# A change to a kernel

A Trainium2 kernel in Tile. Each change is traced through the code before it is run; then its result is given, and at the end why.

## The inputs

From the reference program:

~~~python
D_MODEL = 1024
BATCH = 1
SEQ = 1024
DEPTH = 2
CHUNK = 64
N_MIXERS = 2
N_S5 = (DEPTH + 1) // 2
N_GLA = DEPTH // 2
S5_GROUP = 16
S5_GROUPS = D_MODEL // S5_GROUP
S5_STATE = 64
DT_MIN = 1e-3
DT_MAX = 1e-1
GLA_HEADS = 4
GLA_QK = D_MODEL // 2
GLA_DK = GLA_QK // GLA_HEADS
GLA_DV = D_MODEL // GLA_HEADS
GLA_GATE_RANK = 16
GLA_GATE_TAU = 16.0
GLA_IN = 2 * GLA_QK + D_MODEL + GLA_GATE_RANK + D_MODEL
D_FF = 4 * D_MODEL
EPS = 1e-6
kernel_name = "chunk_causal_s5_gla_hybrid"
~~~

The reference program's inputs, by name, type and shape:

~~~text
x: float32 [1, 1024, 1024]
c: float32 [1, 1024]
w_ada: float32 [2, 1024, 6144]
b_ada: float32 [2, 6144]
norm_mix: float32 [2, 1024]
norm_mlp: float32 [2, 1024]
s5_a_re: float32 [1, 64, 64]
s5_a_im: float32 [1, 64, 64]
s5_log_dt: float32 [1, 64]
s5_b_re: float32 [1, 64, 64, 16]
s5_b_im: float32 [1, 64, 64, 16]
s5_c_re: float32 [1, 64, 16, 64]
s5_c_im: float32 [1, 64, 16, 64]
s5_d: float32 [1, 1024]
s5_w_glu: float32 [1, 1024, 2048]
gla_w_in: float32 [1, 1024, 3088]
gla_w_gate2: float32 [1, 16, 512]
gla_b_gate: float32 [1, 512]
gla_g_norm: float32 [1, 1024]
gla_w_out: float32 [1, 1024, 1024]
w_ff1: float32 [2, 1024, 4096]
w_ff2: float32 [2, 4096, 1024]
norm_final: float32 [1024]
~~~

## The kernel

This version passes the check below.

~~~python
import math
from contextlib import ExitStack
import concourse.bass as bass
import concourse.tile as tile
from concourse import mybir
from concourse.masks import make_identity
from concourse._compat import with_exitstack
F32 = mybir.dt.float32
F32R = mybir.dt.float32r
I32 = mybir.dt.int32
AF = mybir.ActivationFunctionType
ALU = mybir.AluOpType
PSUM = bass.MemoryType.PSUM
DRAM = bass.MemoryType.DRAM
P = 128
L = 1024
D = 1024
KT = D // P
NT = L // P
FF = 4096
TAU = 8
NWA = 5
WCOL = 1056
MAGIC = 12582912.0
EPS = 1e-6
PI = math.pi
TWO_PI = 6.283185
def _split12(v):
    m, e = math.frexp(v)
    return math.ldexp(round(math.ldexp(m, 12)), e - 12)
INV2PI = 1.0 / (2.0 * PI)
INV_A = _split12(INV2PI)
INV_B = _split12(INV2PI - INV_A)
INV_C = INV2PI - INV_A - INV_B
@with_exitstack
def trunk_kernel(ctx, tc, x, c, w_ada, b_ada, norm_mix, norm_mlp, s5_a_re, s5_a_im, s5_log_dt, s5_b_re, s5_b_im,
                 s5_c_re, s5_c_im, s5_d, s5_w_glu, gla_w_in, gla_w_gate2, gla_b_gate, gla_g_norm, gla_w_out,
                 w_ff1, w_ff2, norm_final, out, stop=None):
    nc = tc.nc
    V, S, G, T = nc.vector, nc.scalar, nc.gpsimd, nc.tensor
    cp = ctx.enter_context(tc.tile_pool(name="cp", bufs=1))
    dp = ctx.enter_context(tc.tile_pool(name="dp", bufs=1, space=DRAM))
    ps = ctx.enter_context(tc.tile_pool(name="ps", bufs=1, space=PSUM))
    wp = ctx.enter_context(tc.tile_pool(name="wp", bufs=1))
    def tt(out, a, b, op, e=None):
        (e or V).tensor_tensor(out=out, in0=a, in1=b, op=op)
    def stt(out, a, s, b, op0, op1):
        V.scalar_tensor_tensor(out=out, in0=a, scalar=s, in1=b, op0=op0, op1=op1)
    def ts(out, a, s1, op0, s2=None, op1=None, e=None):
        kw = {} if op1 is None else {"op1": op1}
        (e or V).tensor_scalar(out=out, in0=a, scalar1=s1, scalar2=s2, op0=op0, **kw)
    def act(out, a, f, **kw):
        S.activation(out=out, in_=a, func=f, **kw)
    def f32(ap):
        return ap.bitcast(F32)
    def bank(tag="mm"):
        return ps.tile([P, 512], F32, tag=tag, name=tag, bufs={"mm": 6, "tp": 2}[tag])
    def stg():
        return wp.tile([P, WCOL], F32, tag="stg", name="stg", bufs=3)
    def stage(src, view=None):
        t = stg()[:, :1024]
        nc.sync.dma_start(out=t if view is None else view(t), in_=src)
        return t
    wcount = [0]
    WB = [4]
    wcount = [0]
    WB = [4]
    def wsplit(src, view=None, n=1024, scale=None):
        if src is None:
            s = stg()
            for v, p in view:
                nc.sync.dma_start(out=v(s[:, :n]), in_=p)
            view = None
        else:
            s = stage(src, view)
        if scale is not None:
            tt(s, s, scale, ALU.mult)
        i = wcount[0] % (NWA + WB[0])
        wcount[0] += 1
        pool, nb = (pools["ww"], NWA) if i < NWA else (pools["mp"], WB[0])
        h = pool.tile([P, WCOL], F32R, tag="wh", name="wh", bufs=nb)
        l = pool.tile([P, WCOL], F32R, tag="wl", name="wl", bufs=nb)
        act(h[:, :n], s[:, :n], AF.Copy)
        tt(l[:, :n], s[:, :n], f32(h[:, :n]), ALU.subtract)
        return (h, l) if view is None else (view(h[:, :n]), view(l[:, :n]))
    def wk():
        return wp.tile([P, 1024], F32, tag="wk", name="wk", bufs=3)
    def row(src, tag="row", bufs=3):
        t = pools["ww"].tile([P, 1024], F32, tag=tag, name="row", bufs=bufs)
        nc.sync.dma_start(out=t, in_=src.to_broadcast([P, 1024]))
        return t
    ident = cp.tile([P, P], F32, name="ident")
    make_identity(nc, ident)
    def const(v, name):
        t = cp.tile([P, 1], F32, name=name)
        G.memset(t, v)
        return t
    k_half = cp.tile([P, 8], F32, name="k_half")
    G.memset(k_half, -0.5)
    k_pi2 = const(PI / 2, "k_pi2")
    def rstd_of(ss, n, r=None):
        r = r if r is not None else wp.tile(list(ss.shape), F32, tag="rs", name="rs", bufs=4)
        ts(r, ss, 1.0 / n, ALU.mult, EPS, ALU.add)
        tt(r, r, k_half[:, :ss.shape[1]], ALU.pow, G)
        return r
    def rms(xt, junk):
        ss = wp.tile([P, 1], F32, tag="ss", name="ss", bufs=4)
        act(junk, xt, AF.Square, accum_out=ss)
        return rstd_of(ss, D)
    modr = [[dp.tile([1, D], F32, name=f"mod{i}_{j}") for j in range(6)] for i in range(2)]
    crow = cp.tile([KT, P], F32, name="crow")
    nc.sync.dma_start(out=crow, in_=c.rearrange("o (k p) -> (o k) p", p=P))
    ct_ps = bank("tp")
    T.transpose(ct_ps[:, :KT], crow, ident[:KT, :KT])
    csil = cp.tile([P, KT], F32, name="csil")
    act(csil, ct_ps[:, :KT], AF.Silu)
    csb = cp.tile([P, KT, 32], F32, name="csb")
    V.tensor_copy(out=csb, in_=csil.unsqueeze(2).to_broadcast([P, KT, 32]))
    ones = cp.tile([P, 32], F32, name="ones")
    G.memset(ones, 1.0)
    def ada_dve(l, j):
        acc = pools["ww"].tile([P, 1024], F32, tag="nrow", name="adacc", bufs=1)
        for kt in range(KT):
            w = stage(w_ada[l, kt * P:(kt + 1) * P, 1024 * j:1024 * (j + 1)])
            if kt == 0:
                ts(acc, w, csil[:, 0:1], ALU.mult)
            else:
                stt(acc, w, csil[:, kt:kt + 1], acc, ALU.mult, ALU.add)
        bt = wk()[:32, :]
        nc.sync.dma_start(out=bt, in_=b_ada[l:l + 1, 1024 * j:1024 * (j + 1)].to_broadcast([32, 1024]))
        for q in range(2):
            pst = bank()
            T.matmul(pst[:32, :], ones, acc[:, 512 * q:512 * (q + 1)], start=True, stop=True)
            tt(bt[:, 512 * q:512 * q + 512], pst[:32, :], bt[:, 512 * q:512 * q + 512], ALU.add)
        nc.sync.dma_start(out=modr[l][j], in_=bt[0:1, :])
    def gscale(i, j, norm):
        g = row(modr[i][j])
        n = row(norm, tag="nrow", bufs=1)
        stt(g, g, 1.0, n, ALU.add, ALU.mult)
        return g
    def norm_T(xt, g, sh, evac):
        h = wk()
        r = rms(xt, h)
        stt(h, xt, r, g, ALU.mult, ALU.mult)
        tt(h, h, sh, ALU.add, G)
        for q in range(2):
            pt = bank("tp")
            for k in range(4):
                T.transpose(pt[:, P * k:P * k + P], h[:, P * (4 * q + k):P * (4 * q + k + 1)], ident)
            evac(q, pt.rearrange("p (k t) -> p k t", k=4))
    def hsplit(hd, ld, src):
        act(hd, src, AF.Copy)
        tt(ld, src, f32(hd), ALU.subtract)
    def mm3(pst, ah, al, bh, bl, first, last):
        T.matmul(pst, ah, bh, start=first, stop=False)
        T.matmul(pst, ah, bl, start=False, stop=False)
        T.matmul(pst, al, bh, start=False, stop=last)
    x0 = x[0].rearrange("(c t) d -> c t d", t=TAU)
    def big():
        return wp.tile([P, NT, D], F32, tag="big", name="big", bufs=1)
    xb = big()
    pools = {}
    def openp(name, side):
        pools[name] = tc.alloc_tile_pool(name=name, bufs=1, side=side, reuse_waits="tile")
        return pools[name]
    zp = openp("zp", "right")
    sp = openp("sp", "left")
    spb = openp("spb", "left")
    NG2 = 32
    NB = 3
    NU = 3
    prow = sp.tile([96, P], F32, name="prow")
    nc.sync.dma_start(out=prow[0:32, :], in_=s5_a_re[0].rearrange("(q r) p -> q (r p)", r=2))
    nc.sync.dma_start(out=prow[32:64, :], in_=s5_a_im[0].rearrange("(q r) p -> q (r p)", r=2))
    ldt = sp.tile([96, 2], F32, name="ldt")
    nc.sync.dma_start(out=ldt[64:96, :], in_=s5_log_dt[0:1, :].rearrange("o (q r) -> (o q) r", r=2))
    V.tensor_copy(out=prow[64:96, :].rearrange("q (r p) -> q r p", r=2),
                  in_=ldt[64:96, :].unsqueeze(2).to_broadcast([32, 2, 64]))
    drow = sp.tile([8, P], F32, name="drow")
    nc.sync.dma_start(out=drow, in_=s5_d[0:1, :].rearrange("o (b d) -> (o b) d", d=P))
    Eb = [spb.tile([P, 2, 4, 2, P], F32, name=f"Eb{i}") for i in range(NB)]
    bcs = []
    for i, (sb, sc) in enumerate(((s5_b_re, s5_c_re), (s5_b_im, s5_c_im))):
        e = Eb[i].rearrange("p a q r k -> p (a q r k)")
        cv = e[32:64, :].rearrange("q (h r p) -> q h r p", r=2, h=16)
        bcs.append((e[0:32, :].rearrange("q (x h) -> q h x", h=16), cv.rearrange("q h r p -> q h (r p)")))
        nc.sync.dma_start(out=e[0:32, :], in_=sb[0].rearrange("(q r) p h -> q (r p h)", r=2))
        for r in range(2):
            nc.sync.dma_start(out=cv[:, :, r, :], in_=sc[0].rearrange("(q r) h p -> q r h p", r=2)[:, r])
    arow = sp.tile([24, P], F32, name="arow")
    nc.sync.dma_start(out=arow[0:16, :], in_=b_ada[0:1, 0:2048].rearrange("o (b d) -> (o b) d", d=P))
    nc.sync.dma_start(out=arow[16:24, :], in_=norm_mix[0:1, :].rearrange("o (b d) -> (o b) d", d=P))
    ada_w = {}
    for kt in range(KT):
        for hf in range(2):
            n = 2 * kt + hf
            if n < 3:
                w = stg()[:, :1024]
            elif n < 12:
                w = zp.tile([P, 1024], F32, tag="pz", name="wada", bufs=9)
            elif n == 15:
                w = spb.tile([P, 2, 4, P], F32, tag="LBT", name="LBT", bufs=NB).rearrange("p i q k -> p (i q k)")
            else:
                w = spb.tile([P, 8, P], F32, tag="U", name="U", bufs=NU).rearrange("p g k -> p (g k)")
            nc.sync.dma_start(out=w, in_=w_ada[0, kt * P:(kt + 1) * P, 1024 * hf:1024 * (hf + 1)])
            ada_w[kt, hf] = w
        nc.sync.dma_start(out=xb[:, 7 - kt, :], in_=x0[:, kt, :])
    pt = bank("tp")
    T.transpose(pt[:, :96], prow, ident[:96, :96])
    par = sp.tile([P, 3, NG2], F32, name="par")
    act(par, pt[:, :96].rearrange("p (a q) -> p a q", a=3), AF.Copy)
    ar, ai, ld = par[:, 0, :], par[:, 1, :], par[:, 2, :]
    BT = sp.tile([P, NG2, 2, 16], F32, name="BT")
    CT = sp.tile([P, NG2, 2, 16], F32, name="CT")
    for i in range(2):
        for j, dst in enumerate((BT, CT)):
            pt = bank("tp")
            for h in range(16):
                T.transpose(pt[:, 32 * h:32 * h + 32], bcs[i][j][:, h],
                            ident[32 * j:32 * j + 32, 32 * j:32 * j + 32])
            act(dst[:, :, i, :], pt.rearrange("p (h q) -> p q h", h=16), AF.Copy)
    dexp = sp.tile([8, 2, 4, 32], F32, name="dexp")
    G.memset(dexp, 0.0)
    dcol = sp.tile([P, 2, 8], F32, name="dcol")
    pt = bank("tp")
    for r in range(2):
        V.tensor_copy(out=dexp[:, r, :, 0:16], in_=drow.rearrange("b (q r h) -> b q r h", q=4, r=2)[:, :, r, :])
        T.transpose(pt[:, 8 * r:8 * r + 8], dexp[:, r].rearrange("b q x -> b (q x)"), ident[:8, :8])
    act(dcol, pt[:, :16].rearrange("p (r b) -> p r b", r=2), AF.Copy)
    mask = sp.tile([P, 16], F32, name="mask")
    V.tensor_reduce(out=mask, in_=ident.rearrange("k (q x) -> k x q", q=4)[:, 0:16, :], op=ALU.add,
                    axis=mybir.AxisListType.X)
    kd = dp.tile([8, 32, 8, 240], F32, name="kd")
    zpad = sp.tile([32, 1, 112], F32, name="zpad")
    G.memset(zpad, 0.0)
    nc.sync.dma_start(out=kd.rearrange("b x g k -> (b x g) k").rearrange("(p r) k -> p r k", p=32)[:, :, 0:112], in_=zpad.to_broadcast([32, 64, 112]))
    abk = bank()
    for kt in range(KT):
        for i in range(4):
            T.matmul(abk[32 * i:32 * i + 32, :], csb[:, kt, :],
                     ada_w[kt, i // 2][:, 512 * (i % 2):512 * (i % 2) + 512], start=(kt == 0), stop=(kt == KT - 1))
    n_s = [0]
    def small(shape, dt=F32):
        n_s[0] += 1
        return sp.tile(shape, dt, name=f"s{n_s[0]}")
    def rnd(a):
        k = small(list(a.shape))
        ts(k, a, MAGIC, ALU.add)
        ts(k, k, MAGIC, ALU.subtract)
        return k
    def expo(v, shape):
        ts(v, v, -87.0, ALU.max, 88.0, ALU.min)
        n = small(shape)
        ts(n, v, 1.4426950408889634, ALU.mult)
        n = rnd(n)
        r = small(shape)
        stt(r, n, -0.693359375, v, ALU.mult, ALU.add)
        stt(r, n, 2.12194440e-4, r, ALU.mult, ALU.add)
        q = small(shape)
        ts(q, r, 1.0 / 5040, ALU.mult)
        for k in (720.0, 120.0, 24.0, 6.0, 2.0, 1.0):
            stt(q, q, 1.0 / k, r, ALU.add, ALU.mult)
        ts(n, n, 8388608.0, ALU.mult, 1065353216.0, ALU.add)
        ni = small(shape, I32)
        V.tensor_copy(out=ni, in_=n)
        p2 = f32(ni)
        e = small(shape)
        stt(e, q, 1.0, p2, ALU.add, ALU.mult)
        em = small(shape)
        tt(em, q, p2, ALU.mult)
        stt(em, p2, -1.0, em, ALU.add, ALU.add)
        return e, em
    sh1 = [P, NG2]
    dt, _ = expo(ld, sh1)
    vv = small([P, 2, NG2])
    tt(vv[:, 0, :], ar, dt, ALU.mult)
    ts(vv[:, 1, :], vv[:, 0, :], 8.0, ALU.mult)
    ph = small(sh1)
    tt(ph, ai, dt, ALU.mult)
    mags, ems = expo(vv, [P, 2, NG2])
    mag, mag8, em1 = mags[:, 0, :], mags[:, 1, :], ems[:, 0, :]
    pa = small(sh1, F32R)
    V.tensor_copy(out=pa, in_=ph)
    pb = small(sh1)
    tt(pb, ph, f32(pa), ALU.subtract)
    s1 = small(sh1)
    ts(s1, f32(pa), INV_A, ALU.mult)
    k = rnd(s1)
    tt(s1, s1, k, ALU.subtract)
    sm = small(sh1)
    ts(sm, pb, INV_B, ALU.mult)
    stt(sm, f32(pa), INV_C, sm, ALU.mult, ALU.add)
    stt(sm, pb, INV_A, sm, ALU.mult, ALU.add)
    stt(sm, f32(pa), INV_B, sm, ALU.mult, ALU.add)
    thi = small(sh1)
    tt(thi, s1, sm, ALU.add)
    ts(thi, thi, 768.0, ALU.add)
    ts(thi, thi, 768.0, ALU.subtract)
    tlo = small(sh1)
    tt(tlo, s1, thi, ALU.subtract)
    tt(tlo, tlo, sm, ALU.add)
    tsum = small(sh1)
    tt(tsum, thi, tlo, ALU.add)
    sn = small(sh1)
    act(sn, tsum, AF.Sin, scale=PI)
    ta = small(sh1)
    act(ta, tsum, AF.Abs)
    cn = small(sh1)
    act(cn, ta, AF.Sin, scale=-PI, bias=k_pi2)
    s2 = small(sh1)
    stt(s2, sn, 2.0, sn, ALU.mult, ALU.mult)
    sth = small(sh1)
    stt(sth, sn, 2.0, cn, ALU.mult, ALU.mult)
    cth = small(sh1)
    ts(cth, s2, -1.0, ALU.mult, 1.0, ALU.add)
    Lr = small([P, 9, NG2])
    Li = small([P, 9, NG2])
    G.memset(Lr[:, 0, :], 1.0)
    G.memset(Li[:, 0, :], 0.0)
    tt(Lr[:, 1, :], mag, cth, ALU.mult)
    tt(Li[:, 1, :], mag, sth, ALU.mult)
    nr = small(sh1)
    tt(nr, em1, cth, ALU.mult)
    tt(nr, nr, s2, ALU.subtract)
    ni = Li[:, 1, :]
    den = small(sh1)
    t1 = small(sh1)
    tt(den, ar, ar, ALU.mult)
    tt(t1, ai, ai, ALU.mult)
    tt(den, den, t1, ALU.add)
    rden = small(sh1)
    V.reciprocal(out=rden, in_=den)
    fr = small([P, 2, NG2])
    tt(fr[:, 0, :], nr, ar, ALU.mult)
    tt(t1, ni, ai, ALU.mult)
    tt(fr[:, 0, :], fr[:, 0, :], t1, ALU.add)
    tt(fr[:, 1, :], ni, ar, ALU.mult)
    tt(t1, nr, ai, ALU.mult)
    tt(fr[:, 1, :], fr[:, 1, :], t1, ALU.subtract)
    for i in range(2):
        tt(fr[:, i, :], fr[:, i, :], rden, ALU.mult)
    def tmp(tag="tmp"):
        return (spb if tag == "tmp" else sp).tile([P, 512], F32, tag=tag, name=tag, bufs=6 if tag == "tmp" else 3)
    def cmul(orr, oi, a_r, a_i, b_r, b_i, view, e=None, tag="tmp"):
        for o, p, q, op in ((orr, b_r, b_i, ALU.subtract), (oi, b_i, b_r, ALU.add)):
            t0, t1 = view(tmp(tag)), view(tmp(tag))
            tt(t0, a_r, p, ALU.mult, e)
            tt(t1, a_i, q, ALU.mult, e)
            tt(o, t0, t1, op, e)
    for lo, n in ((1, 1), (2, 2), (4, 4)):
        sh = [P, n, NG2]
        cmul(Lr[:, lo + 1:lo + 1 + n, :], Li[:, lo + 1:lo + 1 + n, :],
             Lr[:, lo:lo + 1, :].to_broadcast(sh), Li[:, lo:lo + 1, :].to_broadcast(sh),
             Lr[:, 1:1 + n, :], Li[:, 1:1 + n, :],
             lambda t: t[:, :n * NG2].rearrange("p (a q) -> p a q", a=n))
    Ln = small([P, 8, NG2])
    ts(Ln, Lr[:, 0:8, :], -1.0, ALU.mult)
    BB = sp.tile([P, NG2, 3, 16], F32, name="BB")
    fsh = [P, NG2, 16]
    cmul(BB[:, :, 0, :], BB[:, :, 1, :],
         fr[:, 0, :].unsqueeze(2).to_broadcast(fsh), fr[:, 1, :].unsqueeze(2).to_broadcast(fsh),
         BT[:, :, 0, :], BT[:, :, 1, :], lambda t: t.rearrange("p (q h) -> p q h", h=16))
    G.tensor_copy(out=BB[:, :, 2, :], in_=BB[:, :, 0, :])
    cF = small([P, 16])
    cC = small([P, 8])
    for i in range(16):
        G.memset(cF[:, i:i + 1], 8.0 * i)
    for i in range(8):
        G.memset(cC[:, i:i + 1], 128.0 * i)
    def phases(cc, n):
        sh = [P, NG2, n]
        a = small(sh)
        ccb = cc.unsqueeze(1).to_broadcast(sh)
        tt(a, thi.unsqueeze(2).to_broadcast(sh), ccb, ALU.mult)
        k = tmp()[:, :NG2 * n].rearrange("p (q n) -> p q n", n=n)
        ts(k, a, MAGIC, ALU.add)
        ts(k, k, MAGIC, ALU.subtract)
        tt(a, a, k, ALU.subtract)
        tt(k, tlo.unsqueeze(2).to_broadcast(sh), ccb, ALU.mult)
        tt(a, a, k, ALU.add)
        return a
    aF = phases(cF, 16)
    aC = phases(cC, 8)
    pt = bank("tp")
    T.transpose(pt[:, :24], arow, ident[:24, :24])
    acol = small([P, 24])
    act(acol, pt[:, :24], AF.Copy)
    mask8 = small([P, 8])
    V.tensor_reduce(out=mask8, in_=ident.rearrange("k (g h) -> k g h", g=8), op=ALU.add, axis=mybir.AxisListType.X)
    sel = small([P, 8, 16])
    V.tensor_reduce(out=sel[:, 0, :], in_=ident.rearrange("k (g h) -> k h g", g=8), op=ALU.add,
                    axis=mybir.AxisListType.X)
    V.tensor_copy(out=sel[:, 1:8, :], in_=sel[:, 0:1, :].to_broadcast([P, 7, 16]))
    mrow = tmp()
    act(mrow, abk, AF.Copy)
    pt = bank("tp")
    for k in range(4):
        T.transpose(pt[:, P * k:P * k + P], mrow[:, P * k:P * k + P], ident)
    mc = small([P, 2, 8])
    tt(mc.rearrange("p j (i k) -> p (j i) k", k=4), pt.rearrange("p (k i x) -> p i k x", k=4, x=32)[:, :, :, 0],
       acol[:, 0:16].rearrange("p (i k) -> p i k", k=4), ALU.add)
    stt(mc[:, 1, :], mc[:, 1, :], 1.0, acol[:, 16:24], ALU.add, ALU.mult)
    mx = small([P, 2, 8, 8])
    tt(mx, mc.unsqueeze(2).to_broadcast([P, 2, 8, 8]),
       mask8.unsqueeze(1).unsqueeze(3).to_broadcast([P, 2, 8, 8]), ALU.mult)
    pt = bank("tp")
    T.matmul(pt[:, 0:128], sel.rearrange("p t h -> p (t h)"), mx.rearrange("p i g b -> p (i g b)"), start=True,
             stop=True)
    gs = small([P, 2, 8, 8])
    act(gs.rearrange("p i g b -> p (i g b)"), pt[:, 0:128], AF.Copy)
    ss = small([P, 8])
    for t in range(TAU):
        act(wk(), xb[:, t, :], AF.Square, accum_out=ss[:, t:t + 1])
    rs = rstd_of(ss, D, small([P, 8]))
    for i in range(NB):
        G.memset(Eb[i], 0.0)
    rot = {}
    def rotation(b):
        sh = [P, 4, 8, 16]
        rt = zp.tile([P, 2, 512], F32, tag="pz", name="rot", bufs=9)
        a = tmp()
        a4 = a.rearrange("p (q c f) -> p q c f", q=4, c=8)
        tt(a4, aC[:, 4 * b:4 * b + 4, :].unsqueeze(3).to_broadcast(sh),
           aF[:, 4 * b:4 * b + 4, :].unsqueeze(2).to_broadcast(sh), ALU.add)
        k = tmp()
        ts(k, a, MAGIC, ALU.add)
        ts(k, k, MAGIC, ALU.subtract)
        tt(a, a, k, ALU.subtract)
        act(rt[:, 1, :], a, AF.Sin, scale=TWO_PI)
        act(rt[:, 0, :], a, AF.Abs)
        act(rt[:, 0, :], rt[:, 0, :], AF.Sin, scale=-TWO_PI, bias=k_pi2)
        rot[b] = rt
    zt, UU, LT, TB, XX = {}, {}, {}, {}, {}
    def feed(b):
        un = wk().rearrange("p (g k) -> p g k", g=8)
        tt(un.rearrange("c g (t h) -> c t g h", h=16),
           xb[:, :, P * b:P * b + P].rearrange("c t (g h) -> c t g h", h=16),
           rs.unsqueeze(2).unsqueeze(3).to_broadcast([P, 8, 8, 16]), ALU.mult, G)
        U = spb.tile([P, 8, P], F32, tag="U", name="U", bufs=NU)
        for hf in range(2):
            pt = bank("tp")
            for g in range(4):
                g8 = 4 * hf + g
                T.transpose(pt[:, P * g:P * g + P], un[:, g8, :], ident)
            for g in range(4):
                g8 = 4 * hf + g
                act(U[:, g8, :], pt[:, P * g:P * g + P], AF.Identity,
                    scale=gs[:, 1, g8, b:b + 1], bias=gs[:, 0, g8, b:b + 1])
        UU[b] = U
    def tables(b):
        q0 = 4 * b
        qs = slice(q0, q0 + 4)
        sh = [P, 4, 8, 16]
        E = stg()[:, :1024].rearrange("p (i q k) -> p i q k", i=2, q=4)
        v4 = lambda t: t.rearrange("p (q k h) -> p q k h", q=4, k=8)
        Lq = [t[:, 0:8, qs].rearrange("p k q -> p q k").unsqueeze(3).to_broadcast(sh) for t in (Lr, Li, Ln)]
        Rq = [t[:, 1:9, qs].rearrange("p k q -> p q k").unsqueeze(3).to_broadcast(sh) for t in (Lr, Li)]
        Cq = [CT[:, qs, i, :].unsqueeze(2).to_broadcast(sh) for i in range(2)]
        Bq = [BB[:, qs, i, :].unsqueeze(2).to_broadcast(sh) for i in range(2)]
        t = [tmp() for _ in range(4)]
        for tx, a_, b_ in ((t[0], Cq[0], Lq[0]), (t[1], Cq[1], Lq[1]), (t[2], Cq[1], Lq[2]), (t[3], Cq[0], Lq[1])):
            tt(v4(tx), a_, b_, ALU.mult)
        Ef = E.rearrange("p i q k -> p i (q k)")
        tt(Ef[:, 0, :], t[0], t[1], ALU.subtract, G)
        tt(Ef[:, 1, :], t[2], t[3], ALU.subtract, G)
        eb = Eb[b % NB]
        for r in range(2):
            rr = slice(64 * r, 64 * r + 64)
            act(eb[rr, :, :, r, :], E[rr], AF.Copy)
        LB = stg()[:, :1024].rearrange("p (i q k) -> p i q k", i=2, q=4)
        LBf = LB.rearrange("p i q (k h) -> p i q k h", k=8)
        cmul(LBf[:, 0], LBf[:, 1], Bq[0], Bq[1], Rq[0], Rq[1], v4, G, 'tmpg')
        LBT = spb.tile([P, 2, 4, P], F32, tag="LBT", name="LBT", bufs=NB)
        for i in range(2):
            pt = bank("tp")
            for q in range(4):
                T.transpose(pt[:, P * q:P * q + P], LB[:, i, q, :], ident)
            act(LBT[:, i].rearrange("p q k -> p (q k)"), pt, AF.Copy)
        Kp = bank("tp")
        for q in range(4):
            for i in range(2):
                T.matmul(Kp[32 * q:32 * q + 32, 0:256], BB[:, q0 + q, i:i + 2, :].rearrange("p i h -> p (i h)"),
                         eb[:, i, q].rearrange("p r k -> p (r k)"), start=(i == 0), stop=(i == 1))
        Kv = Kp[:, 0:256].rearrange("p (r k) -> p r k", r=2)
        Ks = sp.tile([P, 2, P], F32, tag="Ks", name="Ks", bufs=2)
        act(Ks[:, :, 16:], Kv[:, :, 16:], AF.Copy)
        for r in range(2):
            stt(Ks[:, r, 0:16], mask, dcol[:, r, b:b + 1], Kv[:, r, 0:16], ALU.mult, ALU.add)
        for r in range(2):
            nc.sync.dma_start(out=kd[b].rearrange("x (q r) k -> r q x k", r=2)[r, :, :, 112:240], in_=Ks[:, r, :])
        Tb = spb.tile([P, 8, P], F32, tag="Tb", name="Tb", bufs=NB)
        k0 = kd[b, 0:16, :, 0:P]
        nc.sync.dma_start(out=Tb, in_=bass.AP(k0.tensor, k0.offset, [[16, TAU]] + [list(v) for v in k0.ap]))
        LT[b], TB[b] = LBT, Tb
    def states(b):
        U, LBT = UU[b], LT[b]
        qs = slice(4 * b, 4 * b + 4)
        Sp = [bank(), bank()]
        for q in range(4):
            for i in range(2):
                for r in range(2):
                    T.matmul(Sp[i][64 * r:64 * r + 64, P * q:P * q + P], LBT[:, i, q, 64 * r:64 * r + 64],
                             U[:, 2 * q + r, :], start=True, stop=True)
        cs_, sn_ = rot[b][:, 0, :], rot[b][:, 1, :]
        W = spb.tile([P, 2, 512], F32, tag="W", name="W", bufs=1)
        t = [tmp() for _ in range(4)]
        tt(t[0], Sp[0], cs_, ALU.mult)
        tt(t[1], Sp[1], sn_, ALU.mult)
        tt(t[2], Sp[1], cs_, ALU.mult)
        tt(t[3], Sp[0], sn_, ALU.mult)
        tt(W[:, 0, :], t[0], t[1], ALU.add)
        tt(W[:, 1, :], t[2], t[3], ALU.subtract)
        R8 = spb.tile([P, 4, P], F32, tag="R8", name="R8", bufs=1)
        act(R8, mag8[:, qs].unsqueeze(2).to_broadcast([P, 4, P]), AF.Copy)
        G.memset(R8[:, :, 0:1], 0.0)
        for i in range(2):
            V.tensor_tensor_scan(out=W[:, i, :], data0=R8.rearrange("p q c -> p (q c)"), data1=W[:, i, :],
                                 initial=0.0, op0=ALU.mult, op1=ALU.add)
        X = spb.tile([P, 2, 4, P], F32, tag="X", name="X", bufs=2)
        G.memset(X[:, :, :, 0:1], 0.0)
        vc = lambda a: a.rearrange("p (q c) -> p q c", q=4)[:, :, 0:127]
        t = [tmp() for _ in range(4)]
        tt(t[0], W[:, 0, :], cs_, ALU.mult)
        tt(t[1], W[:, 1, :], sn_, ALU.mult)
        tt(t[2], W[:, 1, :], cs_, ALU.mult)
        tt(t[3], W[:, 0, :], sn_, ALU.mult)
        tt(X[:, 0, :, 1:], vc(t[0]), vc(t[1]), ALU.subtract)
        tt(X[:, 1, :, 1:], vc(t[2]), vc(t[3]), ALU.add)
        XX[b] = X
    def output(b):
        U, Tb, X, eb = UU[b], TB[b], XX[b], Eb[b % NB]
        Yp = [bank(), bank()]
        for q in range(4):
            y = Yp[q // 2][:, 256 * (q % 2):256 * (q % 2) + 256]
            for r in range(2):
                T.matmul(y[:, P * r:P * r + P], U[:, 2 * q + r, :], Tb[:, 2 * q + r, :],
                         start=(q % 2 == 0 and r == 0), stop=False)
            for i in range(2):
                T.matmul(y, X[:, i, q, :], eb[:, i, q].rearrange("p r k -> p (r k)"), start=False,
                         stop=(q % 2 == 1 and i == 1))
        z = zp.tile([P, 8, P], F32, tag="pz", name="z", bufs=9)
        zv = z.rearrange("c t (m g h) -> c m g t h", m=2, h=16)
        for m in range(2):
            act(zv[:, m], Yp[m].rearrange("c (g t h) -> c g t h", g=4, t=8), AF.Gelu_apprx_tanh)
        zt[b] = z
    feed(0)
    tables(0)
    rotation(0)
    feed(1)
    tables(1)
    for b in range(1, 8):
        rotation(b)
    for b in range(9):
        if b < 8:
            states(b)
        if b > 0:
            output(b - 1)
        if b + 2 < 8:
            feed(b + 2)
            tables(b + 2)
    if stop == "z":
        for b in range(8):
            nc.sync.dma_start(out=out[0].rearrange("(c t) d -> c t d", t=8)[:, :, P * b:P * b + P], in_=zt[b])
        spb.release()
        sp.release()
        zp.release()
        return
    spb.release()
    sp.release()
    openp("ww", "left")
    hp = openp("hp", "left")
    def hT():
        return [[hp.tile([P, 4, KT, P], F32R, tag="hT", name="hT", bufs=4) for _ in range(2)] for _ in range(2)]
    zT = hT()
    def ztrans(t):
        for q in range(2):
            pt = bank("tp")
            for k in range(4):
                T.transpose(pt[:, P * k:P * k + P], zt[4 * q + k][:, t, :], ident)
            hsplit(zT[t // 4][0][:, t % 4, 4 * q:4 * q + 4, :], zT[t // 4][1][:, t % 4, 4 * q:4 * q + 4, :],
                   pt.rearrange("p (k t) -> p k t", k=4))
    def wset(src):
        w = []
        for k2 in range(4):
            w.append(wsplit(src[2 * k2 * P:(2 * k2 + 2) * P].rearrange("(k p) n -> p k n", p=P),
                            lambda a: a.rearrange("p (k n) -> p k n", k=2)))
        return [(w[kt // 2][0][:, kt % 2, :], w[kt // 2][1][:, kt % 2, :]) for kt in range(KT)]
    def tok_mm(pst, hT_, t, w, cs=slice(None)):
        hh, hl = (hT_[t // 4][i][:, t % 4] for i in range(2))
        for kt in range(KT):
            mm3(pst, hh[:, kt, :], hl[:, kt, :], w[kt][0][:, cs], w[kt][1][:, cs], kt == 0, kt == KT - 1)
    xs = [[dp.tile([P, D], F32, name=f"xs{i}_{t}") for t in range(NT)] for i in (0, 2)]
    xs1 = dp.tile([L, D], F32, name="xs1")
    def put(hT_, t):
        def evac(q, src):
            ks = slice(4 * q, 4 * q + 4)
            hsplit(hT_[t // 4][0][:, t % 4, ks, :], hT_[t // 4][1][:, t % 4, ks, :], src)
        return evac
    def put_natural(hT_, t):
        def evac(q, src):
            ks = slice(4 * q, 4 * q + 4)
            for hf in range(2):
                v = [hT_[hf][i].rearrange("p T k (c t) -> p t k T c", t=TAU)[:, t, ks] for i in range(2)]
                hsplit(v[0], v[1], src[:, :, 64 * hf:64 * hf + 64].rearrange("p k (T c) -> p k T c", c=16))
        return evac
    hM = None
    for j in range(4):
        if j == 0:
            ztrans(0)
            ztrans(1)
        wg = []
        for k2 in range(4):
            src = s5_w_glu[0, 2 * k2 * P:(2 * k2 + 2) * P, :].rearrange("(k p) (v n) -> p k v n", p=P, v=2)
            h, l = wsplit(None, [(lambda a, k=k: a.rearrange("p (k v n) -> p k v n", k=2, v=2)[:, k],
                                  src[:, k, :, 256 * j:256 * j + 256]) for k in range(2)])
            wg += [(h[:, 512 * k:512 * k + 512], l[:, 512 * k:512 * k + 512]) for k in range(2)]
        if j == 0:
            ada_dve(0, 2)
            gt1 = row(modr[0][2])
        js = slice(256 * j, 256 * j + 256)
        for t in range(NT):
            pst = bank()
            tok_mm(pst, zT, t, wg)
            if j == 0 and t + 2 < NT:
                ztrans(t + 2)
            sg = pools["ww"].tile([P, 256], F32, tag="sg", name="sg", bufs=3)
            act(sg, pst[:, 256:], AF.Sigmoid)
            tt(sg, pst[:, 0:256], sg, ALU.mult)
            tt(sg, sg, gt1[:, js], ALU.mult)
            xv = xb[:, 7 - t, :]
            tt(xv[:, js], xv[:, js], sg, ALU.add)
            if j == 3:
                if stop == "xa0":
                    nc.sync.dma_start(out=out[0].rearrange("(c t) d -> c t d", t=TAU)[:, t, :], in_=xv)
                    continue
                nc.sync.dma_start(out=xs[0][t], in_=xv)
                hM = hM or hT()
                norm_T(xv, g2, sh2, put(hM, t))
        if j == 0:
            zp.release()
            openp("mp", "right")
        if j < 3:
            ada_dve(0, 3 + j)
        if j == 2:
            g2 = gscale(0, 4, norm_mlp[0:1, :])
            sh2 = row(modr[0][3])
    pools["mp"].release()
    if stop == "xa0":
        hp.release()
        pools["ww"].release()
        return
    NF = 2
    NFB = FF // (NF * P)
    def mlp(i, hT_, extra, finish):
        mp = openp("mp", "right")
        WB[0] = 2
        gt2 = None
        acc = big()
        for fb in range(NFB):
            w1 = [wsplit(w_ff1[i].rearrange("(k p) f -> p k f", p=P)[:, :, P * f:P * f + P],
                         lambda a: a.rearrange("p (k f) -> p k f", k=KT)) for f in range(NF * fb, NF * fb + NF)]
            a2 = [[mp.tile([P, L], F32R, tag=n, name=n, bufs=NF) for n in ("a2h", "a2l")] for f in range(NF)]
            order = [(f, hf) for hf in range(2) for f in range(NF)] if fb == 0 else \
                    [(f, hf) for f in range(NF) for hf in range(2)]
            for f, hf in order:
                ah, al = a2[f]
                pst = bank()
                for kt in range(KT):
                    mm3(pst, w1[f][0][:, kt, :], w1[f][1][:, kt, :], hT_[hf][0][:, :, kt, :],
                        hT_[hf][1][:, :, kt, :], kt == 0, kt == KT - 1)
                sq = mp.tile([P, 512], F32, tag="sq", name="sq", bufs=2)
                act(sq, pst, AF.Relu)
                stt(sq, pst, 0.0, sq, ALU.max, ALU.mult)
                hs = slice(512 * hf, 512 * hf + 512)
                act(ah[:, hs], sq, AF.Copy)
                tt(al[:, hs], sq, f32(ah[:, hs]), ALU.subtract)
            last = fb == NFB - 1
            w2 = [wsplit(w_ff2[i, P * f:P * f + P, :], scale=gt2 if last else None)
                  for f in range(NF * fb, NF * fb + NF)]
            extra(fb)
            for t in range(NT):
                tsl = slice(P * t, P * t + P)
                for dh in range(2):
                    ds_ = slice(512 * dh, 512 * dh + 512)
                    pst = bank()
                    for f in range(NF):
                        mm3(pst, a2[f][0][:, tsl], a2[f][1][:, tsl], w2[f][0][:, ds_], w2[f][1][:, ds_],
                            f == 0, f == NF - 1)
                    if fb == 0:
                        act(acc[:, t, ds_], pst, AF.Copy)
                    else:
                        tt(acc[:, t, ds_], pst, acc[:, t, ds_], ALU.add)
                if last:
                    finish(t, acc[:, t, :])
            if fb == NFB - 2:
                gt2 = row(modr[i][5])
                for t in range(NT):
                    xr = wk()
                    nc.sync.dma_start(out=xr, in_=xs[i][t])
                    tt(acc[:, t, :], acc[:, t, :], gt2, ALU.mult, G)
                    tt(acc[:, t, :], acc[:, t, :], xr, ALU.add)
        mp.release()
    hG = []
    rows1 = {}
    def ex0(fb):
        if fb % 2 and fb < 12:
            ada_dve(1, fb // 2)
        if fb == NFB - 1:
            rows1["g"] = gscale(1, 1, norm_mix[1:2, :])
            rows1["s"] = row(modr[1][0])
    def fin0(t, xv):
        if stop == "xb0":
            nc.sync.dma_start(out=out[0].rearrange("(c t) d -> c t d", t=TAU)[:, t, :], in_=xv)
            return
        nc.sync.dma_start(out=xs1.rearrange("(c t) d -> c t d", t=TAU)[:, t, :], in_=xv)
        if not hG:
            hG.append(hT())
        norm_T(xv, rows1["g"], rows1["s"], put_natural(hG[0], t))
    mlp(0, hM, ex0, fin0)
    if stop == "xb0":
        hp.release()
        pools["ww"].release()
        return
    hG = hG[0]
    mp = openp("mp", "right")
    NH = 4
    qT = mp.tile([P, NH, L], F32, name="qT")
    m1 = cp.tile([P, P], F32, name="m1")
    G.memset(m1, 1.0)
    G.affine_select(out=m1, in_=m1, compare_op=ALU.is_gt, fill=0.0, base=0, pattern=[[-1, P]], channel_multiplier=1)
    G.memset(m1[64:128, 0:64], 0.0)
    ind = cp.tile([P, 2], F32, name="ind")
    G.memset(ind, 0.0)
    G.memset(ind[0:64, 0:1], 1.0)
    G.memset(ind[64:128, 1:2], 1.0)
    w2a = cp.tile([17, 512], F32, name="w2a")
    nc.sync.dma_start(out=w2a[0:16, :], in_=gla_w_gate2[0])
    nc.sync.dma_start(out=w2a[16:17, :], in_=gla_b_gate[0:1, :])
    w_in = gla_w_in[0]
    WB[0] = 0
    wq = []
    def qweights(f):
        wq.append(wsplit(w_in.rearrange("(k p) f -> p k f", p=P)[:, :, P * f:P * f + P],
                         lambda a: a.rearrange("p (k f) -> p k f", k=KT)))
    def queries(f, hf, th=None):
        w = wq[f]
        n = 512 if th is None else 256
        pst = bank()
        for kt in range(KT):
            hv = [hG[hf][i][:, :, kt, :] for i in range(2)]
            qo = qT[:, f, 512 * hf:512 * hf + 512]
            if th is not None:
                hv = [v.rearrange("p T (c t) -> p T c t", t=TAU)[:, :, :, 4 * th:4 * th + 4] for v in hv]
                qo = qo.rearrange("p (c t) -> p c t", t=TAU)[:, :, 4 * th:4 * th + 4]
            mm3(pst[:, :n], w[0][:, kt, :], w[1][:, kt, :], hv[0], hv[1], kt == 0, kt == KT - 1)
        act(qo, pst[:, :n] if th is None else pst[:, :n].rearrange("p (c t) -> p c t", t=4), AF.Copy,
            scale=float(P) ** -0.5)
    for f in range(3):
        qweights(f)
    for th in range(2):
        for f in range(3):
            for hf in range(2):
                queries(f, hf, th)
    vo = big()
    for j in range(2):
        w = wset(w_in[:, 1024 + 512 * j:1536 + 512 * j])
        for t in range(NT):
            pst = bank()
            tok_mm(pst, hG, t, w)
            act(vo[:, t, 512 * j:512 * j + 512], pst, AF.Copy)
    wkk = []
    for k2 in range(4):
        parts = []
        for j in range(2):
            for o, n, c0 in ((0, 256, 512 + 256 * j), (256, 8, 2048 + 8 * j)):
                parts.append((lambda a, o=o, n=n, j=j: a.rearrange("p (k m) -> p k m", k=2)[:, :, 264 * j + o:264 * j + o + n],
                              w_in[2 * k2 * P:2 * k2 * P + 2 * P, c0:c0 + n].rearrange("(k p) n -> p k n", p=P)))
        h, l = wsplit(None, parts, 1056)
        wkk += [(h[:, 528 * k:528 * k + 528], l[:, 528 * k:528 * k + 528]) for k in range(2)]
    qweights(3)
    gn = row(gla_g_norm[0:1, :])
    kz = [mp.tile([P, 2, 512], F32, name=f"kz{i}") for i in range(2)]
    for i in range(2):
        G.memset(kz[i], 0.0)
    kcs = pools["ww"].tile([P, 1024], F32, tag="nrow", name="kcs", bufs=1)
    decs = {}
    def keys(t):
        kc = kcs[:, 512 * (t % 2):512 * (t % 2) + 512]
        gl = mp.tile([P, 16], F32, tag="gl", name="gl", bufs=2)
        for j in range(2):
            pst = bank()
            tok_mm(pst[:, 0:264], hG, t, wkk, slice(264 * j, 264 * j + 264))
            act(gl[:, 8 * j:8 * j + 8], pst[:, 256:264], AF.Copy)
            act(kc[:, 256 * j:256 * j + 256], pst[:, 0:256], AF.Copy)
        pt = bank("tp")
        T.transpose(pt[:16, :P], gl, ident)
        gT = mp.tile([17, P], F32, tag="gT", name="gT", bufs=2)
        G.memset(gT, 1.0)
        act(gT[0:16, :], pt[:16, :P], AF.Copy)
        zp_ = bank("tp")
        T.matmul(zp_, gT, w2a, start=True, stop=True)
        e1 = wk()[:, :512]
        act(e1, zp_, AF.Abs)
        act(e1, e1, AF.Exp, scale=-1.0)
        act(e1, e1, AF.Ln, bias=1.0)
        stt(e1, zp_, 0.0, e1, ALU.min, ALU.subtract)
        rp = bank("tp")
        T.matmul(rp, m1, e1, start=True, stop=True)
        ge = bank("tp")
        for h in range(NH):
            T.matmul(ge[:, 2 * h:2 * h + 2], e1[:, P * h:P * h + P], ind, start=True, stop=True)
        ek = wk()[:, :512]
        act(ek, rp, AF.Exp, scale=1.0 / 16.0)
        dec = mp.tile([P, NH, 2], F32, tag="dec", name="dec", bufs=3)
        act(dec, ge[:, 0:8].rearrange("p (h c) -> p h c", h=NH), AF.Exp, scale=1.0 / 16.0)
        decs[t] = dec
        for c2 in range(2):
            cr = slice(64 * c2, 64 * c2 + 64)
            tt(kz[t % 2][cr, c2, :], kc[cr, :], ek[cr, :], ALU.mult)
    Ss = [None]
    def attend(t):
        kzt, dec = kz[t % 2], decs[t]
        op = [bank(), bank()]
        for c2 in range(2):
            S_new = mp.tile([P, NH, 256], F32, tag="S", name="S", bufs=2)
            for hp2 in range(2):
                kvp = bank()
                for hh in range(2):
                    h = 2 * hp2 + hh
                    T.matmul(kvp[:, 256 * hh:256 * hh + 256], kzt[:, c2, P * h:P * h + P],
                             vo[:, t, 256 * h:256 * h + 256], start=True, stop=True)
                for hh in range(2):
                    h = 2 * hp2 + hh
                    if Ss[0] is None:
                        act(S_new[:, h, :], kvp[:, 256 * hh:256 * hh + 256], AF.Copy)
                    else:
                        stt(S_new[:, h, :], Ss[0][:, h, :], dec[:, h, c2:c2 + 1],
                            kvp[:, 256 * hh:256 * hh + 256], ALU.mult, ALU.add)
            n0 = P * t + 64 * c2
            for h in range(NH):
                T.matmul(op[h // 2][64 * c2:64 * c2 + 64, 256 * (h % 2):256 * (h % 2) + 256],
                         qT[:, h, n0:n0 + 64], S_new[:, h, :], start=True, stop=True)
            Ss[0] = S_new
        ssq = wp.tile([P, NH], F32, tag="ss4", name="ss4", bufs=2)
        for h in range(NH):
            o_h = op[h // 2][:, 256 * (h % 2):256 * (h % 2) + 256]
            act(pools["ww"].tile([P, 256], F32, tag="sg", name="sg", bufs=3), o_h, AF.Square, accum_out=ssq[:, h:h + 1])
        rsh = rstd_of(ssq, 256)
        for h in range(NH):
            hs = slice(256 * h, 256 * h + 256)
            stt(vo[:, t, hs], op[h // 2][:, 256 * (h % 2):256 * (h % 2) + 256], rsh[:, h:h + 1], gn[:, hs],
                ALU.mult, ALU.mult)
    for t in range(NT + 1):
        if t < NT:
            keys(t)
        if t == 0:
            for hf in range(2):
                queries(3, hf)
        if t > 0:
            attend(t - 1)
    for j in range(2):
        w = wset(w_in[:, 2064 + 512 * j:2576 + 512 * j])
        js = slice(512 * j, 512 * j + 512)
        for t in range(NT):
            pst = bank()
            tok_mm(pst, hG, t, w)
            sr = wk()[:, :512]
            act(sr, pst, AF.Silu)
            tt(vo[:, t, js], vo[:, t, js], sr, ALU.mult)
    if stop == "o":
        for t in range(NT):
            nc.sync.dma_start(out=out[0, P * t:P * t + P, :], in_=vo[:, t, :])
        mp.release()
        hp.release()
        pools["ww"].release()
        return
    oT = hT()
    for t in range(NT):
        for q in range(2):
            pt = bank("tp")
            for k in range(4):
                T.transpose(pt[:, P * k:P * k + P], vo[:, t, P * (4 * q + k):P * (4 * q + k + 1)], ident)
            put(oT, t)(q, pt.rearrange("p (k t) -> p k t", k=4))
    gt1 = row(modr[1][2])
    g2 = gscale(1, 4, norm_mlp[1:2, :])
    sh2 = row(modr[1][3])
    xa = big()
    hM = None
    for j in range(2):
        w = wset(gla_w_out[0][:, 512 * j:512 * j + 512])
        js = slice(512 * j, 512 * j + 512)
        for t in range(NT):
            pst = bank()
            tok_mm(pst, oT, t, w)
            xr = wk()
            nc.sync.dma_start(out=xr[:, 0:512], in_=xs1[P * t:P * t + P, js])
            tt(xa[:, t, js], pst, gt1[:, js], ALU.mult)
            tt(xa[:, t, js], xa[:, t, js], xr[:, 0:512], ALU.add)
            if j == 1:
                if stop == "xa1":
                    nc.sync.dma_start(out=out[0, P * t:P * t + P, :], in_=xa[:, t, :])
                    continue
                nc.sync.dma_start(out=xs[1][t], in_=xa[:, t, :])
                hM = hM or hT()
                norm_T(xa[:, t, :], g2, sh2, put(hM, t))
    mp.release()
    if stop == "xa1":
        hp.release()
        pools["ww"].release()
        return
    rowf = {}
    def ex1(fb):
        if fb == NFB - 1:
            rowf["n"] = row(norm_final.unsqueeze(0))
    def fin1(t, xv):
        o = wk()
        r = rms(xv, o)
        stt(o, xv, r, rowf["n"], ALU.mult, ALU.mult)
        nc.sync.dma_start(out=out[0, P * t:P * t + P, :], in_=o)
    mlp(1, hM, ex1, fin1)
    hp.release()
    pools["ww"].release()
_INS = ['x', 'c', 'w_ada', 'b_ada', 'norm_mix', 'norm_mlp', 's5_a_re', 's5_a_im', 's5_log_dt', 's5_b_re', 's5_b_im',
        's5_c_re', 's5_c_im', 's5_d', 's5_w_glu', 'gla_w_in', 'gla_w_gate2', 'gla_b_gate', 'gla_g_norm', 'gla_w_out',
        'w_ff1', 'w_ff2', 'norm_final']
_OUTS = [((1, 1024, 1024), 'float32')]
def kernel(**inputs):
    import numpy as _np
    import concourse.bacc as _bacc
    import concourse.tile as _tile
    from concourse import mybir as _mybir
    from concourse.bass_utils import run_bass_kernel_spmd as _run
    nc = _bacc.Bacc("TRN2", target_bir_lowering=False, num_devices=1, dynamic_dma_scratch_size=1024)
    arrays, args = {}, []
    for name in _INS:
        a = _np.ascontiguousarray(inputs[name])
        if a.dtype.kind in "iu":
            a = a.astype(_np.int64)
        arrays[f"in_{name}_dram"] = a
        args.append(nc.dram_tensor(f"in_{name}_dram", a.shape, _mybir.dt.from_np(a.dtype), kind="ExternalInput").ap())
    for i, (shape, dtype) in enumerate(_OUTS):
        dt = _mybir.dt.from_np(_np.dtype(dtype))
        args.append(nc.dram_tensor(f"out_{i}_dram", shape, dt, kind="ExternalOutput").ap())
    with _tile.TileContext(nc, schedule_with_timeline_sim=True) as tc:
        trunk_kernel(tc, *args)
    r = _run(nc, [arrays], core_ids=[0])
    got = tuple(r.results[0][f"out_{i}_dram"] for i in range(len(_OUTS)))
    return got[0]
~~~

## The check

Each version is built for the chip and then run in the instruction-level simulator with its race detector on. The run must end, and the outputs must be finite and agree with the reference within bounds. A version can fail by a data race, a semaphore race, a deadlock, NaN or inf, wrong values, a read of memory that it has not written, or a refusal by the build. The simulator fills memory that was never written with NaN and refuses most reads of bytes that still belong to an earlier tile. Tile gives a tile its slot at its first write; tiles of one tag take their slots in the order in which the code first writes them, while other ready work may be reordered; a deadlock over slots is found when the kernel is built.

## Change 1, to the kernel above

~~~diff
--- before.py
+++ after.py
@@ -361,6 +361,16 @@
          fr[:, 0, :].unsqueeze(2).to_broadcast(fsh), fr[:, 1, :].unsqueeze(2).to_broadcast(fsh),
          BT[:, :, 0, :], BT[:, :, 1, :], lambda t: t.rearrange("p (q h) -> p q h", h=16))
     G.tensor_copy(out=BB[:, :, 2, :], in_=BB[:, :, 0, :])
+    pt = bank("tp")
+    T.transpose(pt[:, :24], arow, ident[:24, :24])
+    acol = small([P, 24])
+    act(acol, pt[:, :24], AF.Copy)
+    mask8 = small([P, 8])
+    V.tensor_reduce(out=mask8, in_=ident.rearrange("k (g h) -> k g h", g=8), op=ALU.add, axis=mybir.AxisListType.X)
+    sel = small([P, 8, 16])
+    V.tensor_reduce(out=sel[:, 0, :], in_=ident.rearrange("k (g h) -> k h g", g=8), op=ALU.add,
+                    axis=mybir.AxisListType.X)
+    V.tensor_copy(out=sel[:, 1:8, :], in_=sel[:, 0:1, :].to_broadcast([P, 7, 16]))
     cF = small([P, 16])
     cC = small([P, 8])
     for i in range(16):
@@ -381,39 +391,6 @@
         return a
     aF = phases(cF, 16)
     aC = phases(cC, 8)
-    pt = bank("tp")
-    T.transpose(pt[:, :24], arow, ident[:24, :24])
-    acol = small([P, 24])
-    act(acol, pt[:, :24], AF.Copy)
-    mask8 = small([P, 8])
-    V.tensor_reduce(out=mask8, in_=ident.rearrange("k (g h) -> k g h", g=8), op=ALU.add, axis=mybir.AxisListType.X)
-    sel = small([P, 8, 16])
-    V.tensor_reduce(out=sel[:, 0, :], in_=ident.rearrange("k (g h) -> k h g", g=8), op=ALU.add,
-                    axis=mybir.AxisListType.X)
-    V.tensor_copy(out=sel[:, 1:8, :], in_=sel[:, 0:1, :].to_broadcast([P, 7, 16]))
-    mrow = tmp()
-    act(mrow, abk, AF.Copy)
-    pt = bank("tp")
-    for k in range(4):
-        T.transpose(pt[:, P * k:P * k + P], mrow[:, P * k:P * k + P], ident)
-    mc = small([P, 2, 8])
-    tt(mc.rearrange("p j (i k) -> p (j i) k", k=4), pt.rearrange("p (k i x) -> p i k x", k=4, x=32)[:, :, :, 0],
-       acol[:, 0:16].rearrange("p (i k) -> p i k", k=4), ALU.add)
-    stt(mc[:, 1, :], mc[:, 1, :], 1.0, acol[:, 16:24], ALU.add, ALU.mult)
-    mx = small([P, 2, 8, 8])
-    tt(mx, mc.unsqueeze(2).to_broadcast([P, 2, 8, 8]),
-       mask8.unsqueeze(1).unsqueeze(3).to_broadcast([P, 2, 8, 8]), ALU.mult)
-    pt = bank("tp")
-    T.matmul(pt[:, 0:128], sel.rearrange("p t h -> p (t h)"), mx.rearrange("p i g b -> p (i g b)"), start=True,
-             stop=True)
-    gs = small([P, 2, 8, 8])
-    act(gs.rearrange("p i g b -> p (i g b)"), pt[:, 0:128], AF.Copy)
-    ss = small([P, 8])
-    for t in range(TAU):
-        act(wk(), xb[:, t, :], AF.Square, accum_out=ss[:, t:t + 1])
-    rs = rstd_of(ss, D, small([P, 8]))
-    for i in range(NB):
-        G.memset(Eb[i], 0.0)
     rot = {}
     def rotation(b):
         sh = [P, 4, 8, 16]
@@ -447,16 +424,13 @@
                 act(U[:, g8, :], pt[:, P * g:P * g + P], AF.Identity,
                     scale=gs[:, 1, g8, b:b + 1], bias=gs[:, 0, g8, b:b + 1])
         UU[b] = U
-    def tables(b):
-        q0 = 4 * b
-        qs = slice(q0, q0 + 4)
+    v4 = lambda t: t.rearrange("p (q k h) -> p q k h", q=4, k=8)
+    def tab_e(b):
+        qs = slice(4 * b, 4 * b + 4)
         sh = [P, 4, 8, 16]
         E = stg()[:, :1024].rearrange("p (i q k) -> p i q k", i=2, q=4)
-        v4 = lambda t: t.rearrange("p (q k h) -> p q k h", q=4, k=8)
         Lq = [t[:, 0:8, qs].rearrange("p k q -> p q k").unsqueeze(3).to_broadcast(sh) for t in (Lr, Li, Ln)]
-        Rq = [t[:, 1:9, qs].rearrange("p k q -> p q k").unsqueeze(3).to_broadcast(sh) for t in (Lr, Li)]
         Cq = [CT[:, qs, i, :].unsqueeze(2).to_broadcast(sh) for i in range(2)]
-        Bq = [BB[:, qs, i, :].unsqueeze(2).to_broadcast(sh) for i in range(2)]
         t = [tmp() for _ in range(4)]
         for tx, a_, b_ in ((t[0], Cq[0], Lq[0]), (t[1], Cq[1], Lq[1]), (t[2], Cq[1], Lq[2]), (t[3], Cq[0], Lq[1])):
             tt(v4(tx), a_, b_, ALU.mult)
@@ -467,6 +441,11 @@
         for r in range(2):
             rr = slice(64 * r, 64 * r + 64)
             act(eb[rr, :, :, r, :], E[rr], AF.Copy)
+    def tab_lb(b):
+        qs = slice(4 * b, 4 * b + 4)
+        sh = [P, 4, 8, 16]
+        Rq = [t[:, 1:9, qs].rearrange("p k q -> p q k").unsqueeze(3).to_broadcast(sh) for t in (Lr, Li)]
+        Bq = [BB[:, qs, i, :].unsqueeze(2).to_broadcast(sh) for i in range(2)]
         LB = stg()[:, :1024].rearrange("p (i q k) -> p i q k", i=2, q=4)
         LBf = LB.rearrange("p i q (k h) -> p i q k h", k=8)
         cmul(LBf[:, 0], LBf[:, 1], Bq[0], Bq[1], Rq[0], Rq[1], v4, G, 'tmpg')
@@ -476,6 +455,10 @@
             for q in range(4):
                 T.transpose(pt[:, P * q:P * q + P], LB[:, i, q, :], ident)
             act(LBT[:, i].rearrange("p q k -> p (q k)"), pt, AF.Copy)
+        LT[b] = LBT
+    def tab_k(b):
+        q0 = 4 * b
+        eb = Eb[b % NB]
         Kp = bank("tp")
         for q in range(4):
             for i in range(2):
@@ -491,7 +474,7 @@
         Tb = spb.tile([P, 8, P], F32, tag="Tb", name="Tb", bufs=NB)
         k0 = kd[b, 0:16, :, 0:P]
         nc.sync.dma_start(out=Tb, in_=bass.AP(k0.tensor, k0.offset, [[16, TAU]] + [list(v) for v in k0.ap]))
-        LT[b], TB[b] = LBT, Tb
+        TB[b] = Tb
     def states(b):
         U, LBT = UU[b], LT[b]
         qs = slice(4 * b, 4 * b + 4)
@@ -543,13 +526,50 @@
         for m in range(2):
             act(zv[:, m], Yp[m].rearrange("c (g t h) -> c g t h", g=4, t=8), AF.Gelu_apprx_tanh)
         zt[b] = z
-    feed(0)
-    tables(0)
-    rotation(0)
-    feed(1)
-    tables(1)
-    for b in range(1, 8):
-        rotation(b)
+    ss = small([P, 8])
+    def squares(ts_):
+        for t in ts_:
+            act(wk(), xb[:, t, :], AF.Square, accum_out=ss[:, t:t + 1])
+    with tc.manual_schedule(engines={mybir.EngineType.DVE, mybir.EngineType.Activation, mybir.EngineType.Pool}):
+        tab_e(0)
+        rotation(0)
+        tab_lb(0)
+        tab_e(1)
+        rotation(1)
+        squares((7, 6, 5))
+        rotation(2)
+        tab_k(0)
+        tab_lb(1)
+        squares((4,))
+        rotation(3)
+        rotation(4)
+        tab_k(1)
+        squares((3, 2))
+        rotation(5)
+        rotation(6)
+        squares((1,))
+        rotation(7)
+        mrow = tmp()
+        act(mrow, abk, AF.Copy)
+        pt = bank("tp")
+        for k in range(4):
+            T.transpose(pt[:, P * k:P * k + P], mrow[:, P * k:P * k + P], ident)
+        mc = small([P, 2, 8])
+        tt(mc.rearrange("p j (i k) -> p (j i) k", k=4), pt.rearrange("p (k i x) -> p i k x", k=4, x=32)[:, :, :, 0],
+           acol[:, 0:16].rearrange("p (i k) -> p i k", k=4), ALU.add)
+        stt(mc[:, 1, :], mc[:, 1, :], 1.0, acol[:, 16:24], ALU.add, ALU.mult)
+        mx = small([P, 2, 8, 8])
+        tt(mx, mc.unsqueeze(2).to_broadcast([P, 2, 8, 8]),
+           mask8.unsqueeze(1).unsqueeze(3).to_broadcast([P, 2, 8, 8]), ALU.mult)
+        pt = bank("tp")
+        T.matmul(pt[:, 0:128], sel.rearrange("p t h -> p (t h)"), mx.rearrange("p i g b -> p (i g b)"), start=True,
+                 stop=True)
+        gs = small([P, 2, 8, 8])
+        act(gs.rearrange("p i g b -> p (i g b)"), pt[:, 0:128], AF.Copy)
+        squares((0,))
+        rs = rstd_of(ss, D, small([P, 8]))
+        feed(0)
+        feed(1)
     for b in range(9):
         if b < 8:
             states(b)
@@ -557,7 +577,9 @@
             output(b - 1)
         if b + 2 < 8:
             feed(b + 2)
-            tables(b + 2)
+            tab_e(b + 2)
+            tab_lb(b + 2)
+            tab_k(b + 2)
     if stop == "z":
         for b in range(8):
             nc.sync.dma_start(out=out[0].rearrange("(c t) d -> c t d", t=8)[:, :, P * b:P * b + P], in_=zt[b])
~~~

### Trace

1. The hunks, in order.
 - Hunk 1 moves the `arow` transpose (tag "tp"), `acol`, `mask8` and `sel` ahead of `cF`.
 - Hunk 2 removes those lines from the old place, together with `mrow`, `mc`, `mx`, `gs`, the eight Square passes, `rs`, and `for i in range(NB): G.memset(Eb[i], 0.0)`.
 - Hunks 3 to 6 split `tables` into `tab_e` (stg, tmp, `Eb`), `tab_lb` (stg, tmpg, LBT, tp) and `tab_k` (tp, Ks, `kd`, Tb), and hoist `v4`.
 - Hunk 7 replaces the opening calls by a `tc.manual_schedule` block for DVE, Activation and Pool. It re-creates `mrow`, `mc`, `mx`, `gs`, the squares and `rs`, then calls `feed(0)` and `feed(1)`.
 - Hunk 8 calls the three parts in the main loop.

2. Hunk 1: are the moved operands ready? `arow` is loaded by two DMAs covering rows 0:16 and 16:24, and `ident[:24, :24]` exists by then. `sel[:, 1:8, :]` copies `sel[:, 0:1, :]`, which was written just before. The `pt` bank is read by the `acol` activation and can then be reused. Every moved read has its writer above it.

3. Hunk 2: each removed line is matched to a new place.
 - `acol`, `mask8`, `sel`: hunk 1.
 - `mrow`, `mc`, `mx`, `gs`: hunk 7, in the same internal order.
 - Squares: (7,6,5), (4), (3,2), (1), (0). That is all eight columns of `ss`, and `rs = rstd_of(...)` follows the last one.
 - `G.memset(Eb[i], 0.0)`: no added line contains it. The printed kernel has no other memset of `Eb`; the other memsets name `dexp`, `zpad`, `Lr`, `Li`, `cF`, `cC`, `R8`, `X` and so on. This one is open and is followed in step 4.

4. What needed that memset? `Eb[i]` is `[P, 2, 4, 2, P]`, which is 2·4·2·128 = 2048 floats per partition. In `tab_e` its writer is `act(eb[rr, :, :, r, :], E[rr], AF.Copy)` with `rr = slice(64 * r, 64 * r + 64)`.
 - r=0 writes partitions 0..63 of the half r=0.
 - r=1 writes partitions 64..127 of the half r=1.
 - Partitions 64..127 at r=0 and partitions 0..63 at r=1 are not written. They are the off-diagonal blocks, which the memset made zero.

5. Do the early DMAs fill these blocks? For i = 0, 1 the staging writes `e[0:32, :]` with B, and `cv`, a view of `e[32:64, :]`, with C for both r. Partitions 0..63 of `Eb[0]` and `Eb[1]` therefore hold finite input data, so their r=1 blocks carry stale B and C values. Partitions 64..127 receive nothing. `Eb[2]` receives no DMA at all, because `enumerate` runs over two pairs only. So in `Eb[0]`, partitions 64..127, half r=0, no instruction writes before its first use.

6. Who reads them? `tab_k(0)` issues `T.matmul(Kp[32 * q:32 * q + 32, 0:256], BB[...], eb[:, i, q].rearrange("p r k -> p (r k)"), ...)`. The moving operand is all 128 partitions by 256 columns, both r halves. At q=0, i=0 it takes partitions 64..127, columns 0..127: the unwritten block. A matmul contracts over partitions, so each of columns 0..127 of `Kp` sums in 64 unwritten terms. `BB` has no zero rows to mask them, and a zero times NaN would not mask them either.

7. Could those bytes belong to an earlier tile with benign contents? `spb` is opened near the start, after `cp`, `dp`, `ps`, `wp`, `zp` and `sp`, none of which has been released by then, and `Eb` are individually named tiles in it. No earlier tile is released into that space. The bytes are simply never written, and the simulator holds NaN there.

8. Can the order save it? `tab_e(0)` comes first in the block and `tab_k(0)` follows `tab_lb(0)`. No schedule can write a block that no instruction writes. The stale r=1 data in partitions 0..63 would also give wrong numbers on its own, but it is met in the same matmul as the unwritten block.

9. Do the slots deadlock at build first?
 - "stg" has 3 slots; the first three weights are freed by the `abk` matmuls, which precede the block, and then come E0, LB0, E1, LB1.
 - "pz" has 9: nine `wada`, then `rot` 0..7 and the first z. z1 waits for `rot[0]`, last read in `states(0)`.
 - LBT has 3: one weight, then LBT0 and LBT1.
 - "tmp" has 6: four in `tab_e(0)`, two in `rotation(0)`; `tab_e(1)` waits for Pool's two subtractions, which sit earlier in Pool's order.
 - "tmpg" has 3, used only on Pool, with releases behind it.
 Each wait points to earlier code on another engine, so no cycle appears.

10. Names: `feed` reads `gs` and `rs` through the closure, and both are assigned before `feed(0)` runs. `v4` is defined ahead of `tab_e` and `tab_lb`. `TB[b]` and `LT[b]` are set in `tab_k` and `tab_lb` before `states` and `output` read them. The inside of `manual_schedule` is not printed, and nothing here rests on it.

11. Weighing: the dropped memset is certain on every schedule. The first bad event should be the `tab_k(0)` matmul reading partitions 64..127 of `Eb[0]`, r=0, memory never written. If that read went through, NaN in `Kp`, `Ks`, `kd` and `Tb` would be the consequence, with the stale B and C values summed in beside it. A report phrased as NaN is the main alternative; the cause, and the first step to go wrong, is the unwritten read.

Verdict before the run: it reads memory that it has not written, or goes out of bounds (chance of passing: 3 in 100).

### Result

The version read memory that it had not written, or went out of bounds.

~~~text
RuntimeError: Attempt to read data for sbuf tensor Eb0_115 (id: 17) accessed memory that's partially uninitialized
~~~

## Trying a fix

Steps 3 to 6 found this fault: the message's `Eb0_115` is `Eb[0]`, and "partially uninitialized" fits its unwritten block, partitions 64..127 at r=0. The zeros must return for all three `Eb` tiles, after the `bcs` transposes and before `tab_e(0)`; the place before `rot = {}` meets both.

~~~diff
--- before.py
+++ after.py
@@ -392,4 +392,6 @@
     aF = phases(cF, 16)
     aC = phases(cC, 8)
+    for i in range(NB):
+        G.memset(Eb[i], 0.0)
     rot = {}
     def rotation(b):
~~~

All 2048 floats per partition of each `Eb` tile are zero before `tab_e` writes its diagonal halves, so `tab_k` and `output` read written data. The memsets use existing tiles, add no slot and no space, and wait only for earlier accesses to those tiles, the staging DMAs and the transposes. The remaining risk is a second fault that the first hid in the `manual_schedule` block. Chance of passing: 86 in 100.

The patched version passed the check.

The run confirms that the restored memset clears the fault and that no other failure lay behind it in the check; the patched version was not run on a chip. The patch cures the fault: `tab_k` and `output` need zeros in the off-diagonal blocks, and they have them again. It gives up no part of the reordering, since it restores one deleted line pair ahead of the scheduled block. The code shows no other place to mend.

## Why change 1 failed

A `T.matmul` must not read bytes that nothing has written; the message and the check give this rule. Before the change the deleted memset protected the whole-row reads of `Eb`, and it stood after the transposes that drain B and C. A chip would be harmed (not run): the matmul contracts over partitions, so stale B and C, and whatever partitions 64..127 held, would be summed into `Kp`.

The trace in hindsight. Step 3 decided the case by matching each removed line and finding the memset without a new place; steps 4 to 6 gave the blocks, and their counts hold. Step 9's closing words, that each wait points to code on another engine, are too wide: `cmul` takes four "tmpg" tiles from three slots, all on Pool, so that wait is on Pool's own earlier code; no cycle follows from it. The failing run reached the simulator, so no slot deadlock came first, and the patched version was built as well. Step 9's order within Pool leaned on `tc.manual_schedule`, whose inside is not printed, so step 10's remark that nothing rests on it holds for the names alone. Wrong numbers from the stale values of step 5 did not show in the failing run, which stopped at the unwritten read; the patched version does not have them, since its memset follows the draining transposes.

To carry over. When a change splits and reorders set-up code, match every removed line to a new place. For a buffer written only in diagonal blocks but read whole by a matmul, find who zeroes the other blocks, above all where it earlier served as staging.
